# A change to a kernel

A Trainium2 kernel in Tile for eight cores. Each change is traced through the code before it is run; then its result is given, and at the end why.

## The inputs

From the reference program:

~~~python
D_MODEL = 1024
BATCH = 1
SEQ = 1024
DEPTH = 1
GRID_W = 64
D_CONV = 512
CONV_WIDTH = 31
N_HEADS = 8
HEAD_DIM = 64
D_ATTN = N_HEADS * HEAD_DIM
WIN_H_MAX = 8
WIN_W = 16
N_EXPERTS = 64
TOP_K = 8
N_GROUPS = 8
TOPK_GROUPS = 4
D_EXPERT = 256
D_SHARED = 256
ROUTE_SCALE = 2.5
DISPATCH_BLOCK = 128
EPS = 1e-6
SPLITS = (D_CONV, 2 * D_CONV, 2 * D_CONV + D_ATTN, 2 * D_CONV + 2 * D_ATTN,
          2 * D_CONV + 3 * D_ATTN, 2 * D_CONV + 3 * D_ATTN + D_MODEL)
D_IN = 2 * D_CONV + 3 * D_ATTN + 2 * D_MODEL
kernel_name = 'hybrid_conformer_natten_moe_block'
_drawn_inputs = setup_float32
def setup_float32(seed: int = 0) -> dict:
    key = jax.random.key(0)
    ks = jax.random.split(key, 24)
    L = DEPTH
    f32 = jnp.float32
    def nrm(k, shape, scale):
        return jax.random.normal(k, shape, f32) * scale
    return {
        'x': nrm(ks[0], (BATCH, SEQ, D_MODEL), 1.0),
        'norm_mix_g': 1.0 + nrm(ks[1], (L, D_MODEL), 0.02),
        'w_in': nrm(ks[2], (L, D_MODEL, D_IN), D_MODEL ** -0.5),
        'q_norm_g': 1.0 + nrm(ks[3], (L, HEAD_DIM), 0.02),
        'k_norm_g': 1.0 + nrm(ks[4], (L, HEAD_DIM), 0.02),
        'rpb': nrm(ks[5], (L, N_HEADS, 2 * WIN_H_MAX - 1, 2 * WIN_W - 1), 0.5),
        'conv_dw_w': nrm(ks[6], (L, CONV_WIDTH, 1, D_CONV), CONV_WIDTH ** -0.5),
        'conv_dw_b': nrm(ks[7], (L, D_CONV), 0.02),
        'conv_ln_g': 1.0 + nrm(ks[8], (L, D_CONV), 0.02),
        'conv_ln_b': nrm(ks[9], (L, D_CONV), 0.02),
        'w_conv_out': nrm(ks[10], (L, D_CONV, D_MODEL), D_CONV ** -0.5),
        'w_attn_out': nrm(ks[11], (L, D_ATTN, D_MODEL), D_ATTN ** -0.5),
        'w_o': nrm(ks[12], (L, D_MODEL, D_MODEL), D_MODEL ** -0.5),
        'norm_ffn_g': 1.0 + nrm(ks[13], (L, D_MODEL), 0.02),
        'w_router': nrm(ks[14], (L, D_MODEL, N_EXPERTS), D_MODEL ** -0.5),
        'router_bias': nrm(ks[15], (L, N_EXPERTS), 0.01),
        'w_exp_gate': nrm(ks[16], (L, N_EXPERTS, D_MODEL, D_EXPERT), D_MODEL ** -0.5),
        'w_exp_up': nrm(ks[17], (L, N_EXPERTS, D_MODEL, D_EXPERT), D_MODEL ** -0.5),
        'w_exp_down': nrm(ks[18], (L, N_EXPERTS, D_EXPERT, D_MODEL), D_EXPERT ** -0.5),
        'w_sh_gate': nrm(ks[19], (L, D_MODEL, D_SHARED), D_MODEL ** -0.5),
        'w_sh_up': nrm(ks[20], (L, D_MODEL, D_SHARED), D_MODEL ** -0.5),
        'w_sh_down': nrm(ks[21], (L, D_SHARED, D_MODEL), D_SHARED ** -0.5),
    }
def setup_float32(seed=0):
    import zlib
    import numpy as np
    out = dict(_drawn_inputs(seed))
    spreads = {}
    factors = {'q_norm_g': 2.783, 'k_norm_g': 2.877}
    for name, (base, spread) in spreads.items():
        noise = np.random.default_rng([zlib.crc32(name.encode()), seed]).standard_normal(out[name].shape)
        drawn = base * np.exp(spread * noise) if base else spread * noise
        out[name] = __import__('jax').numpy.asarray(drawn.astype(out[name].dtype))
    for name, factor in factors.items():
        out[name] = (out[name] * factor).astype(out[name].dtype)
    return out
def setup_inputs():
    return {k: jnp.asarray(v).astype(jnp.bfloat16) for k, v in setup_float32(0).items()}
~~~

## The kernel

This version passes the check below. Parts that the changes do not touch are left out, as marked.

~~~python
import numpy as np
import ml_dtypes
from concourse import bass, mybir
from concourse.replica_groups import get_cc_xor_peer_info
BF = mybir.dt.bfloat16
F16 = mybir.dt.float16
F32 = mybir.dt.float32
ALU = mybir.AluOpType
ACTF = mybir.ActivationFunctionType
AX = mybir.AxisListType
EPS = 1e-6
BIG = 1e30
C8 = ("core_a", "core_b", "hbm")
GROUP = [list(range(8))]
CAP = 32
FULL = CAP
LAST = 4
def input_shard_spec():
    return {
        "x": (None, C8, None),
        "rpb": (None, C8, None, None),
        "conv_dw_w": (None, None, None, C8),
        "conv_dw_b": (None, C8),
    }
def kernel(tc, ins, outs):
# ... lines 26 to 29 left out
    V, A, G = nc.vector, nc.scalar, nc.gpsimd
    def after(inst, earlier):
        tc.add_manual_dep(inst.ins, earlier.ins.name,
                          mybir.DependencyInfo(mybir.DependencyClass.Sync, mybir.DependencyReason.DATA), reason="order")
    flow = []
    DEPTH = 3
    def bulk(out, in_):
        i = ld(out=out, in_=in_)
        if len(flow) >= DEPTH:
            after(i, flow[-DEPTH])
        flow.append(i)
        return i
    def bulk_rows(dst, src, step=128):
        k = src.shape[0] // 128
        q = step // 128
        v = src.rearrange("(k p) f -> p k f", p=128)
        for i in range(0, k, q):
            bulk(dst[:, i:i + q], v[:, i:i + q])
    def hold(trigger):
        flow.extend([trigger] * DEPTH)
    def exchange(dst, src, stream, behind=None, **pat):
        with tc.collective(replica_groups=GROUP, shared_outs=[dst], sems=1, stream=stream) as cc:
            inc = cc.remote_dma_broadcast_einops(dst, src, remote_sem=cc.sems[0], **pat)
            trigger = cc.last_trigger
            if behind is not None:
                tc.add_manual_dep(trigger.ins, behind.ins.name,
                                  mybir.DependencyInfo(mybir.DependencyClass.NoSync, mybir.DependencyReason.DATA), reason="order")
            cc.wait_inc(cc.sems[0], inc, acquire=[dst])
            return trigger
    def gather(moves, own):
        sems = [(tc.alloc_semaphore(f"arrived{q}", fresh=True), tc.alloc_semaphore(f"sent{q}", fresh=True)) for q, _, _, _ in moves]
        def engines(peer):
            return bin(peer.peer_dma_mask).count("1")
        def peer_of(logical, rank, arm):
            return get_cc_xor_peer_info(logical, rank, node_id_4=arm.node_id_4)
# ... lines 65 to 82 left out
    with tc.sbuf_pool(name="persist", bufs=1) as pp:
# ... lines 84 to 86 left out
        def b1(shape, dt, name, slot=None):
            if slot is None:
                slot = order[turn[0] % len(order)]
                turn[0] += 1
            return ps.tile(shape, dt, name=name, tag=f"s{slot}", bufs=1)
        def b2(shape, dt, name):
            return ps.tile(shape, dt, name=name, tag="b2", bufs=2)
        lnd = pp.tile([128, 1], F32, name="lnd")
        xo = pp.tile([128, 1024], BF, name="xo")
        ld(out=xo[:], in_=ins["x"][0])
        gm1 = pp.tile([1, 1024], BF, name="gm1")
        expo = pp.tile([128, 8], F32, name="expo")
        V.memset(expo[:], -0.5)
        A.activation(lnd[:], expo[:, 0:1], ACTF.Square)
        lda = nc.scalar.dma_start
        def const(arr, dt, name):
            t = pp.tile(list(arr.shape), dt, name=name)
            src = nc.inline_tensor(arr, name=name + "_c")
            lda(out=t[:], in_=src[:, :])
            return t
# ... lines 107 to 110 left out
        c16 = const(np.concatenate([np.eye(128), np.tile(np.eye(32), (4, 1)), np.triu(np.ones((128, 128)), 1), shift,
                                    np.tile(np.arange(1, CAP + 1), (128, 1)), 2 * np.eye(128)], 1).astype(f16np), F16, "c16")
# ... lines 113 to 115 left out
        rpd = nc.dram_tensor("rpd", [17, 160], BF)
# ... lines 117 to 120 left out
        ones = pp.tile([128, 128], F16, name="ones")
        G.memset(ones[:], 1.0)
        wca = pp.tile([128, 8, 1024], BF, name="wca")
        wcv, wat = wca[:, 0:4], wca[:, 4:8]
        wo = pp.tile([128, 8, 1024], BF, name="wo")
        wsg = pp.tile([128, 8, 512], BF, name="wsg")
        wsd = pp.tile([128, 2, 1024], BF, name="wsd")
        wrt = pp.tile([128, 8, 64], BF, name="wrt")
        NPRE = 5
        weg = [pp.tile([128, 8, 512], BF, name=f"weg{e}") for e in range(NPRE)]
        wed = [pp.tile([128, 2, 1024], BF, name=f"wed{e}") for e in range(NPRE)]
        lnr = pp.tile([128, 2, 512], F16, name="lnr")
        gfb = pp.tile([128, 1024], BF, name="gfb")
        rbb = pp.tile([128, 64], BF, name="rbb")
        ctr = pp.tile([128, 8, 64], F16, name="ctr")
        atr = pp.tile([128, 8, 64], F16, name="atr")
        gr = pp.tile([128, 8, 256], F16, name="gr")
        z = pp.tile([128, 512], F16, name="z")
        zt = pp.tile([128, 512], F16, name="zt")
        zs = pp.tile([128, 512], F16, name="zs")
        cat = pp.tile([128, 8, 128], F16, name="cat")
        lnst = pp.tile([128, 16], F32, name="lnst")
        gh = pp.tile([128, 8], F32, name="gh")
        whl = lnr[:].rearrange("p i (k e) -> p i k e", e=64)
        with tc.manual_schedule(engines={mybir.EngineType.PE, mybir.EngineType.DVE, mybir.EngineType.Activation}):
            with tc.sbuf_pool(name="p1", bufs=1) as p1:
                wi = p1.tile([128, 8, 576], BF, name="wi")
                win = ins["w_in"][0].rearrange("(k p) f -> p k f", p=128)
                def wcols(parts):
                    return [ld(out=wi[:, :, off:off + width], in_=win[:, :, bass.ds(pid * width + base, width)])
                            for off, base, width in parts]
                wcols(((0, 1024, 64), (64, 1536, 64), (128, 2048, 64)))
                dwz = p1.tile([124, 2, 4, 32], BF, name="dwz")
# ... lines 154 to 157 left out
                cs = np.clip(cols - 8, 0, 48)
                inside = (cols[None, :] >= cs[:, None]) & (cols[None, :] < cs[:, None] + 16)
                msk = np.where(np.concatenate([inside, inside], 0), 0.0, BIG).astype(bf16np)
                flip = np.zeros((128, 128), np.float32)
                for i in range(64):
                    flip[63 - i, i] = flip[127 - i, 64 + i] = -1.0
                braw = p1.tile([128, 14, 64], BF, name="braw")
                junk = p1.tile([128, 512], F16, name="junk")
                junkv = p1.tile([128, 512], BF, name="junkv")
                ss = p1.tile([128, 2], F32, name="ss")
                A.activation(junk[:], xo[:, 0:512], ACTF.Square, scale=1.0 / 32, accum_out=ss[:, 0:1])
                V.tensor_tensor_reduce(out=junkv[:], in0=xo[:, 512:1024], in1=xo[:, 512:1024], scale=1.0 / 1024, scalar=0.0,
                                       op0=ALU.mult, op1=ALU.add, accum_out=ss[:, 1:2])
                rs = p1.tile([128, 1], F32, name="rs")
# ... lines 172 to 177 left out
                for i in range(2):
                    hx = p1.tile([128, 512], F16, name=f"hx{i}")
                    V.scalar_tensor_tensor(out=hx[:], in0=xo[:, i * 512:(i + 1) * 512], scalar=rs[:], in1=gmb[:, i],
                                           op0=ALU.mult, op1=ALU.mult)
                    hps = b1([128, 4, 128], F16, "hps", i)
                    for k in range(4):
                        nc.tensor.transpose(hps[:, k, :], hx[:, k * 128:(k + 1) * 128], id16)
                    hto = p1.tile([128, 512], F16, name=f"hto{i}")
                    A.copy(hto[:], hps[:].rearrange("p k t -> p (k t)"))
                    htos.append(hto)
                    hts.append(p1.tile([128, 8, 4, 128], F16, name=f"ht{i}"))
                hd = [t[:].rearrange("p r k t -> p r (k t)") for t in hts]
                with tc.collective(replica_groups=GROUP, shared_outs=hd, sems=2, stream="A") as cc:
# ... lines 191 to 199 left out
                def hcol(k, lo, hi):
                    return hts[k // 4][:, lo:hi, k % 4, :]
# ... lines 202 to 210 left out
                qg = p1.tile([64, 2], BF, name="qg")
                ld(out=qg[:, 0:1], in_=ins["q_norm_g"][0].unsqueeze(1))
                ld(out=qg[:, 1:2], in_=ins["k_norm_g"][0].unsqueeze(1))
                dwb0 = p1.tile([128, 2], BF, name="dwb0")
                for i in range(4):
                    ld(out=dwb0[i * 32:(i + 1) * 32, :], in_=ins["conv_dw_b"][0].rearrange("(g c) -> c g", g=2))
                qgf = p1.tile([64, 1], F32, name="qgf")
                dwb = p1.tile([128, 2], F32, name="dwb")
                def warm(n, ptile):
                    for _ in range(n):
                        mm(ptile[:, 0:512], lhsT=id16, rhs=xo[:, 0:512], start=True, stop=True)
                warm(13, b2([128, 512], F32, "warm"))
                for c in ((320, 2560, 128), (448, 3584, 128)):
# ... lines 224 to 228 left out
                lnb = p1.tile([128, 2, 512], BF, name="lnb")
                bulk(lnb[:, 0], ins["conv_ln_g"][0:1, :].to_broadcast([128, 512]))
                bulk(lnb[:, 1], ins["conv_ln_b"][0:1, :].to_broadcast([128, 512]))
                bulk_rows(wo, ins["w_o"][0])
                bulk(gfb[:], ins["norm_ffn_g"][0:1, :].to_broadcast([128, 1024]))
                bulk(rbb[:], ins["router_bias"][0:1, :].to_broadcast([128, 64]))
                bulk(wrt[:], ins["w_router"][0].rearrange("(k p) f -> p k f", p=128))
# ... lines 236 to 238 left out
                def expert_loads(g, d, first):
                    loads = []
                    for dst, name in ((g[:, :, 0:256], "w_exp_gate"), (g[:, :, 256:512], "w_exp_up")):
                        src = ins[name][0].rearrange("e (k p) f -> p e k f", p=128)
                        for k in (0, 4):
                            loads.append((dst[:, k:k + 4], src[:, bass.ds(first, 1), k:k + 4].rearrange("p e k f -> p (e k) f")))
                    src = ins["w_exp_down"][0].rearrange("e (k p) f -> p e k f", p=128)
                    for k in range(2):
                        loads.append((d[:, k:k + 1], src[:, bass.ds(first, 1), k:k + 1].rearrange("p e k f -> p (e k) f")))
                    return loads
                def load_expert(e):
                    for dst, src in expert_loads(weg[e], wed[e], pid * 8 + e):
                        bulk(dst, src)
                qkf = p1.tile([128, 8, 128], F32, name="qkf")
                qn = p1.tile([128, 8, 128], F16, name="qn")
                vt = p1.tile([128, 8, 64], F16, name="vt")
                qT = p1.tile([64, 1024], F16, name="qT")
                kT = p1.tile([64, 1024], F16, name="kT")
                qss = p1.tile([128, 16], F32, name="qss")
                qrs = p1.tile([128, 16], F32, name="qrs")
                wtab = p1.tile([128, 2, 36], F16, name="wtab")
                diag = p1.tile([128, 72, 32], F16, name="diag")
# ... lines 261 to 263 left out
                def proj_qk(i, ks):
                    for t in range(i * 4, i * 4 + 4):
                        for k in ks:
                            mm(qk[i][:, t % 4 * 2:t % 4 * 2 + 2, :].rearrange("p a b -> p (a b)"), lhsT=hcol(k, t, t + 1), rhs=wi[:, k, 0:128],
                               start=(k == 0 and t % 4 == 0), stop=(k == 7 and t % 4 == 3), skip_group_check=True)
                def proj_v(ks):
                    for t in range(8):
                        for k in ks:
                            mm(vps[:, t, :], lhsT=hcol(k, t, t + 1), rhs=wi[:, k, 128:192],
                               start=(k == 0 and t == 0), stop=(k == 7 and t == 7), skip_group_check=True)
                def make_diag(g):
                    V.tensor_tensor(out=diag[:, g * 36:g * 36 + 36], in0=i32.unsqueeze(1).to_broadcast([128, 36, 32]),
                                    in1=wtab[:, g].unsqueeze(2).to_broadcast([128, 36, 32]), op=ALU.mult)
                for kh in range(2):
# ... lines 278 to 281 left out
                    if kh == 0:
                        for g in range(2):
                            mm(wps[:, g * 36:g * 36 + 36], lhsT=dwz[:, g].rearrange("p a b -> p (a b)"), rhs=sh16[0:124, :], start=g == 0,
                               stop=g == 1, skip_group_check=True)
                        V.tensor_scalar(wtab[:].rearrange("p g j -> p (g j)"), wps[:], 0.5, None, op0=ALU.mult)
                        make_diag(0)
                u = p1.tile([128, 2, 264], F16, name="u")
                V.memset(u[:, :, 0:4], 0.0)
                V.memset(u[:, :, 260:264], 0.0)
                uu = p1.tile([64, 1024], F16, name="uu")
                bt = p1.tile([128, 14, 64], BF, name="bt")
                bi = p1.tile([128, 9, 64], BF, name="bi")
                def square_qk(i):
                    A.activation(qkf[:, i * 4:i * 4 + 4, :].rearrange("p a b -> p (a b)"), qk[i][:].rearrange("p a b -> p (a b)"),
                                 ACTF.Square, scale=0.125)
                def rms_qk(i):
                    s8 = slice(i * 8, i * 8 + 8)
                    V.tensor_reduce(out=qss[:, s8], in_=qkf[:, i * 4:i * 4 + 4, :].rearrange("p a (b d) -> p (a b) d", d=64),
                                    axis=AX.X, op=ALU.add)
                    V.tensor_scalar(qss[:, s8], qss[:, s8], EPS, None, op0=ALU.add)
                    G.tensor_tensor(out=qrs[:, s8], in0=qss[:, s8], in1=expo[:, 0:8], op=ALU.pow)
                def norm_qk(i):
                    V.tensor_tensor(out=qn[:, i * 4:i * 4 + 4, :].rearrange("p a (b d) -> p (a b) d", d=64), in0=qk[i][:],
                                    in1=qrs[:, i * 8:i * 8 + 8].unsqueeze(2).to_broadcast([128, 8, 64]), op=ALU.mult)
                def transpose_qk(i):
                    tps = b1([128, 4, 128], F16, "tps", 3)
                    for t in range(4):
                        nc.tensor.transpose(tps[:, t, :], qn[:, i * 4 + t, :], id16)
                    cl = slice(i * 512, i * 512 + 512)
                    A.activation(qT[:, cl], tps[0:64].rearrange("p a b -> p (a b)"), ACTF.Copy, scale=qgf[:])
                    V.tensor_copy(kT[:, cl], tps[64:128].rearrange("p a b -> p (a b)"))
                aps = {}
                def proj_conv(h, ks):
                    if h not in aps:
                        aps[h] = b1([128, 512], F32, f"aps{h}", 1 + h)
                    for k in ks:
                        mm(aps[h][:], lhsT=wi[:, k, 192:320], rhs=hcol(k, h * 4, h * 4 + 4), start=k == 0, stop=k == 7)
                ths = {}
                def gate_conv(h):
                    ths[h] = p1.tile([64, 512], F16, name="th", bufs=2)
                    A.activation(ths[h][:], aps[h][64:128], ACTF.Tanh, scale=0.5)
                def gated(h):
                    V.scalar_tensor_tensor(out=uu[:, h * 512:(h + 1) * 512], in0=ths[h][:], scalar=1.0, in1=aps[h][0:64],
                                           op0=ALU.add, op1=ALU.mult)
                def phases(g):
                    for p in range(4):
                        V.tensor_copy(u[p * 32:(p + 1) * 32, g, 4:260], uu[g * 32:g * 32 + 32, bass.ds(p, 256, step=4)])
                def conv(g):
                    for j in range(9):
                        mm(cps[:, g * 256:(g + 1) * 256], lhsT=diag[:, g * 36 + j * 4:g * 36 + j * 4 + 4, :].rearrange("p q c -> p (q c)"),
                           rhs=u[:, g, j:j + 256], start=(g == 0 and j == 0), stop=(g == 1 and j == 8), skip_group_check=True)
                square_qk(0)
                A.copy(vt[:], vps[:])
                square_qk(1)
                rms_qk(0)
# ... lines 337 to 353 left out
                oa = p1.tile([128, 8, 64], F16, name="oa")
                blk = {}
                def rows(b):
                    if b < 2:
                        return 0, 8, bt[:, 6 - 2 * b:14 - 2 * b, :]
                    if b < 6:
                        return 2 * b - 4, 9, bi[:]
                    return 8, 8, bt[:, 14 - 2 * b:22 - 2 * b, :]
                def att_scores(b):
                    r0, nr, bias = rows(b)
                    n = nr * 64
                    sps = b2([128, 1024], F32, "sps")
                    mm(sps[:, 0:512], lhsT=qT[:, b * 128:(b + 1) * 128], rhs=kT[:, r0 * 64:r0 * 64 + 512], start=True, stop=True)
                    if nr == 9:
                        mm(sps[:, 512:576], lhsT=qT[:, b * 128:(b + 1) * 128], rhs=kT[:, r0 * 64 + 512:r0 * 64 + 576], start=True, stop=True)
                    blk[b] = sps
                def att_exp(b):
                    r0, nr, bias = rows(b)
                    n, sps = nr * 64, blk[b]
                    sm = p1.tile([128, 576], F32, name="sm", bufs=2)
                    mn = p1.tile([128, 1], F32, name="mn", bufs=2)
                    V.tensor_tensor_reduce(out=sm[:, 0:n], in0=sps[:, 0:n], in1=bias.rearrange("p a b -> p (a b)"), scale=1.0, scalar=3e38,
                                           op0=ALU.add, op1=ALU.min, accum_out=mn[:])
                    pe = p1.tile([128, 576], F16, name="pe", bufs=3)
                    sume = p1.tile([128, 1], F32, name="sume", bufs=3)
                    A.activation(pe[:, 0:n], sm[:, 0:n], ACTF.Exp, scale=-1.0, bias=mn[:], accum_out=sume[:])
                    blk[b] = (pe, sume)
                def att_transpose(b):
# ... lines 382 to 388 left out
                    pT = p1.tile([128, 5, 128], F16, name="pT", bufs=2)
# ... lines 390 to 392 left out
                    rec = p1.tile([128, 1], F32, name="rec", bufs=2)
                    V.reciprocal(rec[:], sume[:])
                    blk[b] = (pT, rec)
                def att_out(b):
                    r0, nr, _ = rows(b)
                    pT, rec = blk[b]
                    ops = b1([128, 64], F32, "ops")
                    for i in range(4):
                        mm(ops[:], lhsT=pT[:, i, :], rhs=vt[:, r0 // 2 + i, :], start=i == 0, stop=(i == 3 and nr == 8))
                    if nr == 9:
                        mm(ops[:], lhsT=pT[0:64, 4, :], rhs=vt[0:64, r0 // 2 + 4, :], start=False, stop=True)
                    A.activation(oa[:, b, :], ops[:], ACTF.Copy, scale=rec[:])
                gt = p1.tile([128, 8, 2, 128], F16, name="gt")
                gates = [(m, h, k) for m in range(2) for h in range(2) for k in range(8)]
                gtile = {}
                def gate_steps(n):
                    for m, h, k in gates[:n]:
                        if k == 0:
                            gtile[0] = b1([128, 512], F32, "gps", 0)
                        gps = gtile[0]
                        mm(gps[:], lhsT=wi[:, k, 320 + m * 128:448 + m * 128], rhs=hcol(k, h * 4, h * 4 + 4),
                           start=k == 0, stop=k == 7)
                        if k == 7:
                            A.activation(gt[:, h * 4:(h + 1) * 4, m, :], gps[:].rearrange("p (a b) -> p a b", a=4), ACTF.Tanh, scale=0.5)
                    del gates[:n]
                cv = p1.tile([64, 1024], F16, name="cv")
                cvp = p1.tile([128, 2, 256], F16, name="cvp")
                def conv_phases(g):
                    for p in range(4):
                        (G if g == 0 else V).tensor_copy(cv[g * 32:(g + 1) * 32, bass.ds(3 - p, 256, step=4)], cvp[p * 32:(p + 1) * 32, g])
# ... lines 423 to 433 left out
                gate_steps(8)
                cps = None
                c2 = ctr[:].rearrange("p r f -> p (r f)")
                for b in range(8):
# ... lines 438 to 444 left out
                    if b == 1:
# ... lines 446 to 448 left out
                        for g in range(2):
                            A.activation(cvp[:, g], cps[:, g * 256:(g + 1) * 256], ACTF.Identity, bias=dwb[:, g:g + 1])
                        conv_phases(0)
                        conv_phases(1)
# ... lines 453 to 455 left out
                    if b == 2:
# ... lines 457 to 459 left out
                        ct = p1.tile([128, 8, 64], F16, name="ct")
                        V.tensor_copy(ct[:], ctp[:])
                        exchange(ctr[:], ct[:], "A", rearrange="R p S f -> S p R f")
                    if b == 4:
                        V.tensor_scalar(lnr[:], lnb[:], 0.5, None, op0=ALU.mult)
                        V.bn_stats(lnst[:, 0:6], c2)
                        V.bn_aggr(lnst[:, 8:10], lnst[:, 0:6])
                        V.tensor_scalar(lnst[:, 10:11], lnst[:, 9:10], EPS, None, op0=ALU.add)
                        lnp = G.tensor_tensor(out=lnst[:, 11:12], in0=lnst[:, 10:11], in1=expo[:, 0:1], op=ALU.pow)
                    if b == 5:
                        V.tensor_scalar(z[:], c2, lnst[:, 8:9], lnst[:, 11:12], op0=ALU.subtract, op1=ALU.mult)
                        V.tensor_tensor(out=z[:], in0=z[:], in1=lnr[:, 0], op=ALU.mult)
                        V.tensor_tensor(out=z[:], in0=z[:], in1=lnr[:, 1], op=ALU.add)
                        A.activation(zt[:], z[:], ACTF.Tanh)
                    if b == 6:
                        V.scalar_tensor_tensor(out=zs[:], in0=zt[:], scalar=1.0, in1=z[:], op0=ALU.add, op1=ALU.mult)
# ... lines 476 to 485 left out
                wg = p1.tile([128, 8, 64], F32, name="wg")
                gps2 = b1([128, 8], F32, "gps2")
                for k in range(8):
                    mm(gps2[:, k:k + 1], lhsT=gfb[0:1, k * 128:(k + 1) * 128], rhs=ones[0:1, 0:1], start=k == 0, stop=k == 7,
                       skip_group_check=True)
                V.tensor_scalar(gh[:], gps2[:], 0.5, None, op0=ALU.mult)
                V.tensor_tensor(out=wg[:], in0=wrt[:], in1=gh[:].unsqueeze(2).to_broadcast([128, 8, 64]), op=ALU.mult)
                V.tensor_copy(whl[:, 0], wg[:])
                V.tensor_tensor(out=whl[:, 1], in0=wg[:], in1=whl[:, 0], op=ALU.subtract)
            with tc.sbuf_pool(name="p2", bufs=1, reuse_waits="tile") as p2:
                weg.append(p2.tile([128, 8, 512], BF, name="weg5"))
                wed.append(p2.tile([128, 2, 1024], BF, name="wed5"))
# ... lines 498 to 509 left out
                for hf in range(2):
                    t1 = p2.tile([128, 4, 128], F16, name=f"t1{hf}")
# ... lines 512 to 515 left out
                for k in range(4):
                    nc.tensor.transpose(p5[:, k, :], a2[:, k * 128:(k + 1) * 128], id16)
                A.copy(cat[:, 4:8, :], p5[:])
                xT1 = b2([128, 4, 128], F32, "xT1")
                xT2 = b2([128, 2, 128], F32, "xT2")
                xT3 = b1([128, 2, 128], F32, "xT3", 0)
                def xT(c, w=1):
                    if c >= 6:
                        return xT3[:, c - 6:c - 6 + w, :]
                    if c >= 4:
                        return xT2[:, c - 4:c - 4 + w, :]
                    return xT1[:, c:c + w, :]
                for c in range(8):
                    mm(xT(c)[:, 0], lhsT=xo[:, c * 128:(c + 1) * 128], rhs=twoI, start=c in (0, 4, 6), stop=False, skip_group_check=True)
                mT = p2.tile([128, 8, 128], F16, name="mT")
                for hf in range(2):
# ... lines 532 to 536 left out
                    t2 = p2.tile([128, 4, 128], F16, name="t2", bufs=2)
                    V.scalar_tensor_tensor(out=t2[:], in0=gr[:, hf * 4:hf * 4 + 4, 128:256], scalar=1.0, in1=ya[:], op0=ALU.add, op1=ALU.mult)
                    V.tensor_tensor(out=mT[:, hf * 4:hf * 4 + 4, :], in0=t1s[hf][:], in1=t2[:], op=ALU.add)
                i64f = p2.tile([128, 64], F32, name="i64f")
                G.iota(i64f[:], pattern=[[1, 64]], base=0, channel_multiplier=0, allow_small_or_imprecise_dtypes=True)
                rbh = p2.tile([128, 64], F32, name="rbh")
                V.tensor_scalar(rbh[:], rbb[:], 0.5, None, op0=ALU.add)
                x2 = p2.tile([128, 1024], F32, name="x2")
                h2 = p2.tile([128, 1024], BF, name="h2")
                x2T = cat
                h2T = p2.tile([128, 8, 128], F16, name="h2T")
                sq = p2.tile([128, 8, 128], BF, name="sq")
                lps = b1([128, 64], F32, "lps")
                ssp = b1([128, 1], F32, "ssp")
                def mix(cs, js):
                    for j in js:
                        for c in cs:
                            mm(xT(c)[:, 0], lhsT=wo[:, j, c * 128:(c + 1) * 128], rhs=mT[:, j, :], start=False, stop=j == 7,
                               skip_group_check=True)
                def piece(cs):
                    c = slice(cs[0], cs[-1] + 1)
                    A.activation(sq[:, c, :], xT(cs[0], len(cs)), ACTF.Square, scale=0.5)
                    V.tensor_scalar(x2T[:, c, :], xT(cs[0], len(cs)), 0.5, None, op0=ALU.mult)
                def logits(cs):
                    for c in cs:
                        mm(ssp[:], lhsT=sq[:, c, :], rhs=ones[:, 0:1], start=c == 0, stop=c == 7, skip_group_check=True)
                    for c in cs:
                        for i in range(2):
                            mm(lps[:], lhsT=x2T[:, c, :], rhs=whl[:, i, c, :], start=c == 0 and i == 0, stop=c == 7 and i == 1, skip_group_check=True)
                xps = [b2([128, 512], F32, f"xps{n}") for n in range(2)]
                rows2 = [(n, j) for n in range(2) for j in range(-1, 8)]
                def token_rows(count):
                    for n, j in rows2[:count]:
                        hs = slice(n * 512, (n + 1) * 512)
                        mm(xps[n][:], lhsT=twoI if j < 0 else mT[:, j, :], rhs=xo[:, hs] if j < 0 else wo[:, j, hs], start=j < 0, stop=j == 7)
                        if j == 7 and n == 0:
                            A.activation(x2[:, hs], xps[n][:], ACTF.Copy, scale=0.5)
                    del rows2[:count]
                mix(range(4), range(4))
                mix(range(4), range(4, 8))
                piece(range(4))
                mix(range(4, 6), range(8))
                piece(range(4, 6))
                mix(range(6, 8), range(8))
                piece(range(6, 8))
                logits(range(4))
                logits(range(4, 6))
                token_rows(1)
                logits(range(6, 8))
                s1 = p2.tile([128, 1], F32, name="s1")
                V.tensor_scalar(s1[:], ssp[:], 1.0 / 1024, EPS, op0=ALU.mult, op1=ALU.add)
                r2 = p2.tile([128, 1], F32, name="r2")
                pw = G.tensor_tensor(out=r2[:], in0=s1[:], in1=expo[:, 0:1], op=ALU.pow)
                r2h = p2.tile([128, 1], F32, name="r2h")
                ph = G.tensor_scalar(r2h[:], r2[:], 0.5, None, op0=ALU.mult)
                sc = p2.tile([128, 64], F32, name="sc")
                A.activation(sc[:], lps[:], ACTF.Tanh, scale=r2[:])
                hg = G.tensor_tensor(out=h2T[:], in0=x2T[:], in1=gh[:].unsqueeze(2).to_broadcast([128, 8, 128]), op=ALU.mult)
                tc.add_manual_dep(hg.ins, ph.ins.name,
                                  mybir.DependencyInfo(mybir.DependencyClass.NoSync, mybir.DependencyReason.DATA), reason="order")
                token_rows(12)
                A.activation(x2[:, 512:1024], gfb[:, 0:512], ACTF.Copy, scale=r2[:])
                G.tensor_tensor(out=h2[:, 0:512], in0=x2[:, 0:512], in1=x2[:, 512:1024], op=ALU.mult)
                bs = p2.tile([128, 64], F32, name="bs")
                V.scalar_tensor_tensor(out=bs[:], in0=sc[:], scalar=0.5, in1=rbh[:], op0=ALU.mult, op1=ALU.add)
                m8 = p2.tile([128, 8, 8], F32, name="m8")
                for g in range(8):
                    V.max(out=m8[:, g, :], in_=bs[:, g * 8:(g + 1) * 8])
                gs = p2.tile([128, 8], F32, name="gs")
                V.tensor_tensor(out=gs[:], in0=m8[:, :, 0], in1=m8[:, :, 1], op=ALU.add)
                g8 = p2.tile([128, 8], F32, name="g8")
                V.max(out=g8[:], in_=gs[:])
                V.tensor_scalar(gs[:], gs[:], g8[:, 3:4], -BIG, op0=ALU.is_lt, op1=ALU.mult)
                V.tensor_tensor(out=bs[:].rearrange("p (g e) -> p g e", g=8), in0=bs[:].rearrange("p (g e) -> p g e", g=8),
                                in1=gs[:].unsqueeze(2).to_broadcast([128, 8, 8]), op=ALU.add)
                V.max(out=g8[:], in_=bs[:])
                sel = p2.tile([128, 64], F16, name="sel")
                V.tensor_scalar(sel[:], bs[:], g8[:, 7:8], None, op0=ALU.is_ge)
                pos = b1([128, 2, 64], F32, "pos")
                mm(pos[:, 0], lhsT=tri, rhs=sel[:], start=True, stop=True)
                mm(pos[:, 1], lhsT=ones[:], rhs=sel[:], start=True, stop=True)
                token_rows(8)
                pm1 = p2.tile([128, 64], F16, name="pm1")
                V.scalar_tensor_tensor(out=pm1[:], in0=pos[:, 0], scalar=1.0, in1=sel[:], op0=ALU.add, op1=ALU.mult)
                psa_pool.__exit__(None, None, None)
                psb_pool = tc.psum_pool(name="psb", bufs=1, reuse_waits="tile")
                ps2 = psb_pool.__enter__()
                def bm(shape, dt, name):
                    return ps2.tile(shape, dt, name=name, tag="m", bufs=4)
                acc = [ps2.tile([128, 512], F32, name=f"acc{n}") for n in range(2)]
                gp, up = (ps2.tile([128, 2, 256], F32, name=n) for n in ("gp", "up"))
                xrs = [p2.tile([128, 8, 8, CAP], BF, name=f"xr{i}")[:] for i in range(2)]
                xrs.append(wca[:, 6:8].rearrange("p a f -> p (a f)").rearrange("p (r k a) -> p r k a", r=8, k=8))
                yrs = [p2.tile([128, 2, 1024], F16, name=f"yr{i}")[:] for i in range(2)]
                yrs.append(gr[:].rearrange("p r f -> p (r f)").rearrange("p (b f) -> p b f", b=2))
                pm3 = pm1[:].rearrange("p (s e) -> p s e", s=8)
                state, ohs = {}, {}
                def onehot(e):
                    oh = p2.tile([128, 8, CAP], BF, name="oh", bufs=3)
                    V.tensor_tensor(out=oh[:], in0=iot.unsqueeze(1).to_broadcast([128, 8, CAP]),
                                    in1=pm3[:, :, e:e + 1].to_broadcast([128, 8, CAP]), op=ALU.is_equal)
                    ohs[e] = oh
                def dispatch(e):
                    oh = ohs[e]
                    xs = p2.tile([128, 8, 8, CAP], BF, name="xs", bufs=2)
                    for k2 in range(4):
                        xp = bm([128, 2, 256], F32, "xp")
                        for i in range(2):
                            k = k2 * 2 + i
                            mm(xp[:, i, :], lhsT=h2[:, k * 128:(k + 1) * 128], rhs=oh[:].rearrange("p s a -> p (s a)"), start=True, stop=True)
                        dst = xs[:, :, k2 * 2:k2 * 2 + 2, :].rearrange("p s k a -> p k s a")
                        src = xp[:].rearrange("p k (s a) -> p k s a", s=8)
                        if k2 % 2 == 0:
                            A.copy(dst, src)
                        else:
                            V.tensor_copy(dst, src)
                    xr = xrs[e % 3]
                    t = exchange(xr.rearrange("p r k a -> p r (k a)"), xs[:].rearrange("p s k a -> p s (k a)"), "A",
                                 rearrange="R p S f -> S p R f")
                    state[e] = [xr]
                    return t
                def weigh(e):
                    woh = p2.tile([128, 8, CAP], F16, name="woh", bufs=2)
                    V.tensor_tensor(out=woh[:], in0=ohs[e][:], in1=wt3[:, :, e:e + 1].to_broadcast([128, 8, CAP]), op=ALU.mult)
                    ohs[e] = woh
                def weigh_t(e):
                    wps2 = bm([128, 2, 128], F16, "wps2")
                    for b in range(2):
                        nc.tensor.transpose(wps2[:, b, :], ohs[e][:].rearrange("p s (a b) -> p b (s a)", b=2)[:, b, :], id16)
                    woT = p2.tile([128, 2, 128], F16, name="woT", bufs=4)
                    A.copy(woT[:], wps2[:])
                    state[e].append(woT)
                def shapes(e):
                    return [nc.tensor.shape_register(4 + (e % 2) * 2 + i) for i in range(2)]
                def set_shapes(e):
                    ne = nc.tensor.value_load(most[0:1, e:e + 1], min_val=1, max_val=CAP)
                    nc.tensor.move_shape(shapes(e), [[(1, ne), (8 * CAP, 8)], [(1, ne), (CAP, 8)]])
                def expert_up(e):
                    xr = state[e][0]
                    rin, rout = shapes(e)
                    for t, c in ((gp, 0), (up, 256)):
                        for f in range(2):
                            o = t[:, f, :].rearrange("p (s a) -> p s a", a=CAP).shape_from_register(rout)
# ... lines 680 to 682 left out
                    th = p2.tile([128, 2, 256], F16, name="eth", bufs=2)
                    A.activation(th[:], gp[:], ACTF.Tanh, scale=0.5)
                    sg = p2.tile([128, 2, 256], F32, name="esg", bufs=2)
                    V.scalar_tensor_tensor(out=sg[:], in0=th[:], scalar=1.0, in1=gp[:], op0=ALU.add, op1=ALU.mult)
                    ac = p2.tile([128, 2, 8, CAP], F16, name="eac", bufs=4)
                    V.tensor_tensor(out=ac[:].rearrange("p f s a -> p f (s a)"), in0=sg[:], in1=up[:], op=ALU.mult)
                    state[e].append(ac)
                def expert_down(e, behind):
                    ac = state[e][1]
                    av = ac[:].rearrange("p f s (a b) -> p f b (s a)", b=2)
                    y = p2.tile([128, 2, 1024], F16, name="y", bufs=2)
                    yr = yrs[e % 3]
                    for b in range(2):
                        for n in range(2):
                            yp = bm([128, 512], F32, "yp")
                            for f in range(2):
                                mm(yp[:], lhsT=av[:, f, b, :], rhs=wed[e][:, f, n * 512:(n + 1) * 512], start=f == 0, stop=f == 1)
                            if n == 0:
                                A.copy(y[:, b, 0:512], yp[:])
                            else:
                                V.tensor_copy(y[:, b, 512:1024], yp[:])
                    exchange(yr, y[:], "B", behind, rearrange="R (S a) b f -> S (R a) b f")
                    state[e].append(yr)
                def combine(e):
                    woT, yr = state[e][2], state[e][3]
                    for n in range(2):
                        for b in range(2):
                            mm(acc[n][:], lhsT=woT[:, b, :], rhs=yr[:, b, n * 512:(n + 1) * 512], start=False, stop=False,
                               skip_group_check=True)
                cov = p2.tile([128, 64], F32, name="cov")
                over = p2.tile([128, 1], F32, name="over")
                overi = p2.tile([128, 1], mybir.dt.int32, name="overi")
                V.scalar_tensor_tensor(out=cov[:], in0=pos[:, 1], scalar=float(FULL), in1=ones[:, 0:64], op0=ALU.is_gt, op1=ALU.mult, accum_out=over[:])
                onehot(0)
                V.scalar_tensor_tensor(out=h2[:, 512:1024], in0=xps[1][:], scalar=r2h[:], in1=gfb[:, 512:1024], op0=ALU.mult, op1=ALU.mult)
                A.activation(x2[:, 512:1024], xps[1][:], ACTF.Copy, scale=0.5)
                cnt = p2.tile([128, 64], F32, name="cnt")
                A.copy(cnt[:], pos[:, 1])
                cntr = p2.tile([128, 8, 8], F32, name="cntr")
                exchange(cntr[:], cnt[:].rearrange("p (s e) -> p s e", s=8), "C", rearrange="R p S f -> S p R f")
                V.tensor_copy(overi[:, 0:1], over[:])
                most = p2.tile([128, 8], mybir.dt.int32, name="most")
                onehot(1)
                for t in (gp, up):
                    A.activation(t[:].rearrange("p a b -> p (a b)"), xo[:, 0:512], ACTF.Copy, scale=0.0)
                dispatch(0)
                mostf = p2.tile([128, 8], F32, name="mostf")
                V.tensor_reduce(mostf[:], cntr[:].rearrange("p r e -> p e r"), axis=AX.X, op=ALU.max)
                V.tensor_scalar(most[:], mostf[:], 1.0, float(CAP), op0=ALU.max, op1=ALU.min)
                wsum = p2.tile([128, 1], F32, name="wsum")
                wt = p2.tile([128, 64], F32, name="wt")
                V.tensor_scalar(sc[:], sc[:], 0.5, 0.5, op0=ALU.mult, op1=ALU.add)
                V.scalar_tensor_tensor(out=wt[:], in0=sel[:], scalar=1.0, in1=sc[:], op0=ALU.mult, op1=ALU.mult, accum_out=wsum[:])
                V.reciprocal(wsum[:], wsum[:])
                wt16 = p2.tile([128, 64], F16, name="wt16")
                V.tensor_scalar(wt16[:], wt[:], wsum[:], 1.25, op0=ALU.mult, op1=ALU.mult)
                hr2 = p2.tile([128, 1], F32, name="hr2")
                V.scalar_tensor_tensor(out=hr2[:], in0=r2[:], scalar=2.0, in1=r2[:], op0=ALU.mult, op1=ALU.mult)
                wt3 = wt16[:].rearrange("p (s e) -> p s e", s=8)
                trig = dispatch(1)
                sgu = bm([128, 512], F32, "sgu")
                for k in range(8):
                    mm(sgu[:], lhsT=h2T[:, k, :], rhs=wsg[:, k, :], start=k == 0, stop=k == 7)
                onehot(2)
                set_shapes(0)
                sth = p2.tile([128, 256], F16, name="sth")
                sg = p2.tile([128, 256], F32, name="sg")
                sact = p2.tile([128, 256], F16, name="sact")
                sT = p2.tile([128, 2, 128], F16, name="sT")
                flag = nc.values_load(overi[0:1, 0:1], min_val=0, max_val=64)
                with tc.If(flag > 0):
                    wov = p2.tile([128, 64], F32, name="wov")
                    V.scalar_tensor_tensor(out=wov[:], in0=pm1[:], scalar=float(FULL), in1=wt16[:], op0=ALU.is_gt, op1=ALU.mult)
                    jo = p2.tile([128, 64], F32, name="jo")
                    mx = p2.tile([128, 8], F32, name="mx")
                    ix = p2.tile([128, 8], mybir.dt.uint32, name="ix")
                    ixf = p2.tile([128, 1], F32, name="ixf")
                    wcol = p2.tile([128, 1], F32, name="wcol")
                    with tc.For_i(0, flag, 1):
                        V.max(out=mx[:], in_=cov[:])
                        V.max_index(out=ix[:], in_max=mx[:], in_values=cov[:])
                        V.tensor_copy(ixf[:], ix[:, 0:1])
                        V.tensor_scalar(jo[:], i64f[:], ixf[:], None, op0=ALU.is_equal)
                        which = nc.sync.value_load(ix[0:1, 0:1], min_val=0, max_val=63)
                        og, od_ = weg[3], wed[3]
                        for dst, src in expert_loads(og, od_, which):
                            ld(out=dst, in_=src)
                        V.scalar_tensor_tensor(out=cov[:], in0=jo[:], scalar=0.5, in1=cov[:], op0=ALU.is_lt, op1=ALU.mult)
                        V.scalar_tensor_tensor(out=jo[:], in0=jo[:], scalar=2.0, in1=wov[:], op0=ALU.mult, op1=ALU.mult, accum_out=wcol[:])
                        ogu = gp[:].rearrange("p a b -> p (a b)")
                        for k in range(8):
                            mm(ogu, lhsT=h2T[:, k, :], rhs=og[:, k, :], start=k == 0, stop=k == 7)
                        A.activation(sth[:], ogu[:, 0:256], ACTF.Tanh, scale=r2[:])
                        V.scalar_tensor_tensor(out=sg[:], in0=sth[:], scalar=1.0, in1=ogu[:, 0:256], op0=ALU.add, op1=ALU.mult)
                        V.scalar_tensor_tensor(out=sact[:], in0=sg[:], scalar=hr2[:], in1=ogu[:, 256:512], op0=ALU.mult, op1=ALU.mult)
# ... lines 778 to 781 left out
                        for n in range(2):
# ... lines 783 to 785 left out
                            hs = slice(n * 512, (n + 1) * 512)
                            V.scalar_tensor_tensor(out=x2[:, hs], in0=oy[:], scalar=wcol[:], in1=x2[:, hs], op0=ALU.mult, op1=ALU.add)
                hold(trig)
                for e in range(3, 8):
                    load_expert(e)
                A.activation(sth[:], sgu[:, 0:256], ACTF.Tanh, scale=r2[:])
                V.scalar_tensor_tensor(out=sg[:], in0=sth[:], scalar=1.0, in1=sgu[:, 0:256], op0=ALU.add, op1=ALU.mult)
                V.scalar_tensor_tensor(out=sact[:], in0=sg[:], scalar=hr2[:], in1=sgu[:, 256:512], op0=ALU.mult, op1=ALU.mult)
                weigh(0)
                for e in range(LAST):
                    expert_up(e)
                    set_shapes(e + 1)
                    if e == 0:
# ... lines 799 to 801 left out
                        V.tensor_copy(sT[:], stp[:])
                    trig = dispatch(e + 2)
                    if e == 0:
                        for f in range(2):
# ... lines 806 to 816 left out
                for e in fin:
# ... lines 818 to 820 left out
                    if e + 2 < 8:
                        dispatch(e + 2)
                    if e < 7:
                        weigh(e + 1)
# ... lines 825 to 831 left out
                for q in range(4):
                    o = (q % 2) * ne * 512
                    ylast.append(weg[1 + q // 2][:].rearrange("p a f -> p (a f)")[:, o:o + ne * 512].rearrange("p (g f) -> p g f", f=256))
                    yrlast.append(weg[3 + q // 2][:].rearrange("p a f -> p (a f)")[:, o:o + ne * 512].rearrange("p (g f) -> p g f", f=256))
                    outp.append(gfb[:, q * 256:(q + 1) * 256])
                def down_piece(q, part=range(ne)):
                    for i in part:
# ... lines 839 to 844 left out
                        if (q * ne + i) % 2 == 0:
                            A.copy(ylast[q][:, i * 2:i * 2 + 2], yp[:])
                        else:
                            V.tensor_copy(ylast[q][:, i * 2:i * 2 + 2], yp[:])
                    if part[-1] == ne - 1:
                        exchange(yrlast[q], ylast[q], "ABDE"[q], rearrange="R (S a) g f -> S (R a) g f")
                def combine_piece(q):
                    n, lo = q // 2, (q % 2) * 256
                    for i, e in enumerate(fin):
                        for b in range(2):
                            mm(acc[n][:, lo:lo + 256], lhsT=state[e][2][:, b, :], rhs=yrlast[q][:, i * 2 + b, :], start=False,
                               stop=e == 7 and b == 1, skip_group_check=True)
                    V.tensor_tensor(out=outp[q], in0=acc[n][:, lo:lo + 256], in1=x2[:, q * 256:(q + 1) * 256], op=ALU.add)
                od = outs[0][0].rearrange("(r p) f -> p r f", p=128)
                late = [wsd, wed[0], wed[1], wsg]
                def place(q):
                    return late[q][:].rearrange("p a f -> p (a f)")[:, 0:2048].rearrange("p (r f) -> p r f", r=8)
                def send_out(*qs):
                    gather([(q, place(q), outp[q], late[q]) for q in qs], gfb)
                    for q in qs:
                        ld(out=od[:, 0, q * 256:(q + 1) * 256], in_=outp[q])
                        ld(out=od[:, 1:8, q * 256:(q + 1) * 256], in_=place(q)[:, 1:8])
# ... lines 867 to 875 left out
                send_out(2, 3)
                psb_pool.__exit__(None, None, None)
~~~

## The check

Each version is built for the chip and then run in the instruction-level simulator with its race detector on. The run must end, and the outputs must be finite and agree with the reference within bounds. A version can fail by a data race, a semaphore race, a deadlock, NaN or inf, wrong values, a read of memory that it has not written, or a refusal by the build. The simulator fills memory that was never written with NaN and refuses most reads of bytes that still belong to an earlier tile. Tile gives a tile its slot at its first write; tiles of one tag take their slots in the order in which the code first writes them, while other ready work may be reordered; a deadlock over slots is found when the kernel is built.

## Change 1, to the kernel above

~~~diff
--- before.py
+++ after.py
@@ -594,8 +594,8 @@
                 hg = G.tensor_tensor(out=h2T[:], in0=x2T[:], in1=gh[:].unsqueeze(2).to_broadcast([128, 8, 128]), op=ALU.mult)
                 tc.add_manual_dep(hg.ins, ph.ins.name,
                                   mybir.DependencyInfo(mybir.DependencyClass.NoSync, mybir.DependencyReason.DATA), reason="order")
+                A.activation(x2[:, 512:1024], gfb[:, 0:512], ACTF.Copy, scale=r2[:])
                 token_rows(12)
-                A.activation(x2[:, 512:1024], gfb[:, 0:512], ACTF.Copy, scale=r2[:])
                 G.tensor_tensor(out=h2[:, 0:512], in0=x2[:, 0:512], in1=x2[:, 512:1024], op=ALU.mult)
                 bs = p2.tile([128, 64], F32, name="bs")
                 V.scalar_tensor_tensor(out=bs[:], in0=sc[:], scalar=0.5, in1=rbh[:], op0=ALU.mult, op1=ALU.add)
@@ -615,6 +615,8 @@
                 pos = b1([128, 2, 64], F32, "pos")
                 mm(pos[:, 0], lhsT=tri, rhs=sel[:], start=True, stop=True)
                 mm(pos[:, 1], lhsT=ones[:], rhs=sel[:], start=True, stop=True)
+                cnt = p2.tile([128, 64], F32, name="cnt")
+                A.copy(cnt[:], pos[:, 1])
                 token_rows(8)
                 pm1 = p2.tile([128, 64], F16, name="pm1")
                 V.scalar_tensor_tensor(out=pm1[:], in0=pos[:, 0], scalar=1.0, in1=sel[:], op0=ALU.add, op1=ALU.mult)
@@ -636,7 +638,7 @@
                     V.tensor_tensor(out=oh[:], in0=iot.unsqueeze(1).to_broadcast([128, 8, CAP]),
                                     in1=pm3[:, :, e:e + 1].to_broadcast([128, 8, CAP]), op=ALU.is_equal)
                     ohs[e] = oh
-                def dispatch(e):
+                def dispatch(e, odd=0):
                     oh = ohs[e]
                     xs = p2.tile([128, 8, 8, CAP], BF, name="xs", bufs=2)
                     for k2 in range(4):
@@ -646,7 +648,7 @@
                             mm(xp[:, i, :], lhsT=h2[:, k * 128:(k + 1) * 128], rhs=oh[:].rearrange("p s a -> p (s a)"), start=True, stop=True)
                         dst = xs[:, :, k2 * 2:k2 * 2 + 2, :].rearrange("p s k a -> p k s a")
                         src = xp[:].rearrange("p k (s a) -> p k s a", s=8)
-                        if k2 % 2 == 0:
+                        if k2 % 2 == odd:
                             A.copy(dst, src)
                         else:
                             V.tensor_copy(dst, src)
@@ -715,17 +717,13 @@
                 V.scalar_tensor_tensor(out=cov[:], in0=pos[:, 1], scalar=float(FULL), in1=ones[:, 0:64], op0=ALU.is_gt, op1=ALU.mult, accum_out=over[:])
                 onehot(0)
                 V.scalar_tensor_tensor(out=h2[:, 512:1024], in0=xps[1][:], scalar=r2h[:], in1=gfb[:, 512:1024], op0=ALU.mult, op1=ALU.mult)
-                A.activation(x2[:, 512:1024], xps[1][:], ACTF.Copy, scale=0.5)
-                cnt = p2.tile([128, 64], F32, name="cnt")
-                A.copy(cnt[:], pos[:, 1])
                 cntr = p2.tile([128, 8, 8], F32, name="cntr")
                 exchange(cntr[:], cnt[:].rearrange("p (s e) -> p s e", s=8), "C", rearrange="R p S f -> S p R f")
                 V.tensor_copy(overi[:, 0:1], over[:])
                 most = p2.tile([128, 8], mybir.dt.int32, name="most")
                 onehot(1)
-                for t in (gp, up):
-                    A.activation(t[:].rearrange("p a b -> p (a b)"), xo[:, 0:512], ACTF.Copy, scale=0.0)
-                dispatch(0)
+                A.activation(x2[:, 512:1024], xps[1][:], ACTF.Copy, scale=0.5)
+                dispatch(0, 1)
                 mostf = p2.tile([128, 8], F32, name="mostf")
                 V.tensor_reduce(mostf[:], cntr[:].rearrange("p r e -> p e r"), axis=AX.X, op=ALU.max)
                 V.tensor_scalar(most[:], mostf[:], 1.0, float(CAP), op0=ALU.max, op1=ALU.min)
@@ -740,6 +738,8 @@
                 V.scalar_tensor_tensor(out=hr2[:], in0=r2[:], scalar=2.0, in1=r2[:], op0=ALU.mult, op1=ALU.mult)
                 wt3 = wt16[:].rearrange("p (s e) -> p s e", s=8)
                 trig = dispatch(1)
+                for t in (gp, up):
+                    A.activation(t[:].rearrange("p a b -> p (a b)"), xo[:, 0:512], ACTF.Copy, scale=0.0)
                 sgu = bm([128, 512], F32, "sgu")
                 for k in range(8):
                     mm(sgu[:], lhsT=h2T[:, k, :], rhs=wsg[:, k, :], start=k == 0, stop=k == 7)
~~~

### Trace

1. The diff, hunk by hunk.
 - Hunk 1: `A.activation(x2[:, 512:1024], gfb[:, 0:512], ACTF.Copy, scale=r2[:])` moves ahead of `token_rows(12)`.
 - Hunk 2: `cnt` and `A.copy(cnt[:], pos[:, 1])` move up to just after the `pos` matmuls, before `token_rows(8)`.
 - Hunks 3 and 4: `dispatch(e, odd=0)` chooses which `k2` go to ScalarE.
 - Hunk 5: the old `cnt` lines leave; the `x2` write from `xps[1]` moves after `onehot(1)`; the `gp`/`up` zeroing leaves; `dispatch(0, 1)`.
 - Hunk 6: the `gp`/`up` zeroing lands after `dispatch(1)`, before `sgu`.

2. Hunk 1: does `token_rows(12)` touch `x2[:, 512:1024]`? `rows2` holds 18 entries, n in 0..1 and j in -1..7. `token_rows(1)` takes (0,-1). The twelve take (0,0)..(0,7), then (1,-1)..(1,2). At (0,7) ScalarE writes `x2[:, 0:512]` from `xps[0]`. The moved write covers columns 512 to 1023, disjoint. The GpSimd product reads both halves after both writes in program order, and Tile tracks those dependencies. `r2` was written by `pw` earlier and `sc` already reads it on ScalarE. Under the manual schedule ScalarE now runs the `gfb` scaling first, waiting on `r2`. No cycle: `r2` depends on `ssp` matmuls already issued on the PE. Closed.

3. Hunk 2: who writes `pos[:, 1]` before `cnt` reads it? `mm(pos[:, 1], lhsT=ones[:], rhs=sel[:], start=True, stop=True)` is directly above. `pos` is [128,2,64] F32, 512 bytes, within one bank. The two matmuls each use start; the second clears bits, not data, as the Trainium skill's PSUM page states, and nothing accumulates afterwards in `pos[:, 0]`.
 Could ScalarE's read of `pos` meet VectorE's `pm1` read of `pos[:, 0]` in one bank? That page says two engines on one bank × quadrant collide even read against read. Tile's same-bank tracking serializes two engines within a tensor, so `pm1` waits for the copy. `cov` reads `pos` later on VectorE, also ordered. `token_rows(8)` requests eight entries but only 5 remain, (1,3)..(1,7); at n=1 it adds no ScalarE write. Closed.

4. Does `cnt` take its slot at another time with harm? `cnt` has its own tag in `p2`, same shape, 256 bytes; total size is unchanged. Its reader, `exchange(cntr[:], cnt[:]...)`, still follows. `psa_pool.__exit__` comes after the copy, so the last reads of `pos` there remain `cov`, present after exit before too, along with `xps[1]`.

5. The pool `psb` uses `reuse_waits="tile"`: its tiles sit on banks of psa tiles. `bm` takes 4 banks, `acc` 2, `gp` and `up` 1 each: 8 banks in all. `gp`/`up` get slots at first write, formerly the zeroing before `dispatch(0)`, now after `dispatch(1)`. Which old tiles they overlay is not printed. If the xps[1] bank is reused by an `m` slot, the moved `x2` read still precedes the first `xp` write in ScalarE order: `A.activation(x2..., xps[1])` then `dispatch(0, 1)`. The PE's `xp` matmul would wait for that read; the read waits only on `xps[1]` matmuls done earlier on PE. `h2[:, 512:1024]` reads `xps[1]` on VectorE before `onehot(1)`. No cycle.

6. WAR on `x2[:, 512:1024]`: the GpSimd product reads it, and the moved write waits; GpSimd depends on hunk 1's ScalarE writes, already issued. `dispatch(0)` needs `h2` both halves, written by GpSimd and VectorE. Closed.

7. Swapped engines: for `dispatch(0, 1)`, k2 = 0 and 2 go to VectorE, 1 and 3 to ScalarE. `dst` for k2=0 is `xs` columns k 0..1, all four k2 still written once. BF SBUF output from F32 PSUM is legal on both. With `m` bufs=4, four `xp` fill four slots; `dispatch(1)` reuses them after their copies. `V.tensor_copy` for k2=0 sits after `onehot(1)` and `overi`, none awaiting later ScalarE work.

8. Zeroing `gp`/`up`: who reads them before? `expert_up(0)` is the first matmul writer, and its shape-register output may leave columns unwritten, so zeros matter. The `tc.If` body also writes `gp`. Both follow the new position. Does anything between old and new places touch them? `dispatch` uses `bm` only; `sgu` is `bm`. `xo[:, 0:512]` is still live; Copy with scale 0.0 of finite data is 0. PE `sgu` does not wait on it beyond order. Matmuls in `expert_up` are partly left out; their start flags are unchanged.

9. Does `sgu`'s slot depend on the zeroing? `sgu` is the ninth `m` tile; its slot comes free after one of `dispatch(1)`'s copies, which the code writes before the zeroing. `trig` still belongs to `dispatch(1)`. The zeroing waits at most for psa tiles' readers, all issued earlier: `mostf`, `wt` and peers use no PSUM.

10. Forecast: all moves keep a writer before each reader and no new wait points forward. The riskiest access is the later first write of `gp`/`up`, closed by its place before `set_shapes(0)`, the `tc.If` and `expert_up(0)`. A pass is expected, with residual risk in pool overlay timing.

Verdict before the run: it passes the check (chance of passing: 88 in 100).

### Result

The version passed the check.

## Why change 1 passed

A near version deadlocked:

~~~text
concourse.bass_interp.DeadlockException: Deadlock detected!
Core 0, ins I-1091, BassTilePoolBoundary (release boundary of pool psa) from kernel.py::623 deadlocked waiting for instruction I-1124, InstActivation from kernel.py::727 to complete in instruction I-1091
Core 0, ins I-1091, BassTilePoolBoundary (release boundary of pool psa) from kernel.py::623 deadlocked waiting for instruction I-3973, BassTileRelease from test.py::544 to start in instruction I-1091
Core 0, ins I-1092, BassTilePoolBoundary (alloc boundary of pool psb) from kernel.py::625 deadlocked waiting for instruction I-1091, BassTilePoolBoundary (release boundary of pool psa) from kernel.py::623 to start in instruction I-1092
[cut]
~~~

From that version to this one:

~~~diff
--- before.py
+++ after.py
@@ -639,5 +639,5 @@
                                     in1=pm3[:, :, e:e + 1].to_broadcast([128, 8, CAP]), op=ALU.is_equal)
                     ohs[e] = oh
-                def dispatch(e, also=None):
+                def dispatch(e, odd=0):
                     oh = ohs[e]
                     xs = p2.tile([128, 8, 8, CAP], BF, name="xs", bufs=2)
@@ -649,10 +649,8 @@
                         dst = xs[:, :, k2 * 2:k2 * 2 + 2, :].rearrange("p s k a -> p k s a")
                         src = xp[:].rearrange("p k (s a) -> p k s a", s=8)
-                        if k2 % 2 == 0:
+                        if k2 % 2 == odd:
                             A.copy(dst, src)
                         else:
                             V.tensor_copy(dst, src)
-                        if also is not None and k2 == 0:
-                            also()
                     xr = xrs[e % 3]
                     t = exchange(xr.rearrange("p r k a -> p r (k a)"), xs[:].rearrange("p s k a -> p s (k a)"), "A",
@@ -725,5 +723,6 @@
                 most = p2.tile([128, 8], mybir.dt.int32, name="most")
                 onehot(1)
-                dispatch(0, lambda: A.activation(x2[:, 512:1024], xps[1][:], ACTF.Copy, scale=0.5))
+                A.activation(x2[:, 512:1024], xps[1][:], ACTF.Copy, scale=0.5)
+                dispatch(0, 1)
                 mostf = p2.tile([128, 8], F32, name="mostf")
                 V.tensor_reduce(mostf[:], cntr[:].rearrange("p r e -> p e r"), axis=AX.X, op=ALU.max)
~~~

The place that could most easily have broken is the last reader of an old PSUM tile, `xps[1]`. The change issues `A.activation(x2[:, 512:1024], xps[1][:], ACTF.Copy, scale=0.5)` before `dispatch(0, 1)`, whose `xp` tiles belong to the new pool. ScalarE, under the manual schedule, therefore finishes with the old pool before its queue meets any copy out of the new one.

The near version passed that read as a lambda, called after k2 = 0. There `A.copy(dst, src)` stood ahead of it on ScalarE. The message names I-1124, an `InstActivation` from the line holding that lambda: psa's release boundary I-1091 waits for it, and psb's alloc boundary I-1092 waits for I-1091. The closing edges follow from the code, since the printed message is cut: the copy needs the `xp` matmul, the matmul needs psb's bank, and the activation is queued behind the copy.

The rule, from code and message together: under the manual schedule, where the new pool sits on the old pool's banks, every reader of the old pool must precede, on its in-order engine, anything that needs the new pool. The early read supplies this whichever engine copies k2 = 0. By the code, `odd` alone, with the lambda kept, would also have put the read ahead of ScalarE's first copy, since k2 = 0 then goes to VectorE; no run of that is shown. The boundary names indicate that Tile likely found the cycle while building.

On a chip. No chip run of this version is shown, and a pass in the simulator leaves that open.

The trace in hindsight. Step 5 decided it: it found the read of `xps[1]` ahead of the first `xp` write and closed the cycle. It made this conditional on the bank being reused; the near message shows the pool's boundary itself waiting for the read.

Step 8 is false in "`expert_up(0)` is the first matmul writer": in code order `mm(ogu, ...)` in the `tc.If` body writes `gp` first when `flag > 0`. The conclusion stands, because the zeroing precedes both. Step 5 is also inexact in "the read waits only on `xps[1]` matmuls": the same instruction writes `x2[:, 512:1024]`, so it also waits for the GpSimd product, as step 6 says. That product's inputs are written earlier on ScalarE, so no cycle follows. The counts in steps 2, 3, 5 and 9 (18 entries, 5 left, 512 bytes, 8 banks, ninth `m` tile) hold.

Step 8 also leaned on the left-out lines of `expert_up`. The pass settles the overlay doubt in the checker.

To carry over. When a read of an old PSUM pool's tile is moved near the first use of the pool that replaces it, check that the read stands, on its own in-order engine, ahead of every instruction that reads or writes a tile of the new pool.
